# A change to a kernel

A Trainium2 kernel in raw Bass. Each change is traced through the code before it is run; then its result is given, and at the end why.

## The inputs

From the reference program:

~~~python
D_MODEL = 1024
BATCH = 1
SEQ = 512
DEPTH = 2
CHUNK = 64
N_META = 16
META_PAD = CHUNK - N_META
N_A_LAYERS = DEPTH // 2
N_B_LAYERS = DEPTH - N_A_LAYERS
ROPE_THETA = 10000.0
NORM_EPS = 1e-6
NEG_INF = -1e30
RET_HEADS = 4
RET_QK_DIM = D_MODEL // RET_HEADS
RET_V_DIM = 2 * RET_QK_DIM
RET_QK_WIDTH = RET_HEADS * RET_QK_DIM
RET_VAL_WIDTH = RET_HEADS * RET_V_DIM
RET_IN_WIDTH = 2 * RET_QK_WIDTH + 2 * RET_VAL_WIDTH
SWA_HEAD_DIM = 64
SWA_Q_HEADS = D_MODEL // SWA_HEAD_DIM
SWA_KV_HEADS = 4
SWA_GROUP = SWA_Q_HEADS // SWA_KV_HEADS
SWA_WINDOW = 128
WINDOW_CHUNKS = SWA_WINDOW // CHUNK
KV_WIDTH = SWA_KV_HEADS * SWA_HEAD_DIM
N_GROUPS = 4
EXPERTS_PER_GROUP = 4
N_EXPERTS = N_GROUPS * EXPERTS_PER_GROUP
EXPERT_FF = 256
TOP_K_INNER = 2
kernel_name = "yoco_retention_swa_sink_hier_moe"
_drawn_inputs = setup_inputs
def setup_inputs(seed: int = 0) -> dict:
    key = jax.random.key(seed)
    ks = jax.random.split(key, 24)
    f32 = jnp.float32
    def nrm(k, shape, fan_in):
        return jax.random.normal(k, shape, f32) * (fan_in ** -0.5)
    def gain(k, shape):
        return 1.0 + 0.02 * jax.random.normal(k, shape, f32)
    return {
        "x": jax.random.normal(ks[0], (BATCH, SEQ, D_MODEL), f32),
        "meta_tokens": jax.random.normal(ks[1], (N_META, D_MODEL), f32),
        "ret_norm": gain(ks[2], (N_A_LAYERS, D_MODEL)),
        "ret_w_in": nrm(ks[3], (N_A_LAYERS, D_MODEL, RET_IN_WIDTH), D_MODEL),
        "ret_w_out": nrm(ks[4], (N_A_LAYERS, RET_VAL_WIDTH, D_MODEL), RET_VAL_WIDTH),
        "kv_norm": gain(ks[5], (D_MODEL,)),
        "kv_w": nrm(ks[6], (D_MODEL, 2 * KV_WIDTH), D_MODEL),
        "kv_b": 0.02 * jax.random.normal(ks[7], (2 * KV_WIDTH,), f32),
        "swa_norm": gain(ks[8], (N_B_LAYERS, D_MODEL)),
        "swa_w_q": nrm(ks[9], (N_B_LAYERS, D_MODEL, SWA_Q_HEADS * SWA_HEAD_DIM), D_MODEL),
        "swa_b_q": 0.02 * jax.random.normal(ks[10], (N_B_LAYERS, SWA_Q_HEADS * SWA_HEAD_DIM), f32),
        "swa_sinks": 0.5 * jax.random.normal(ks[11], (N_B_LAYERS, SWA_Q_HEADS), f32),
        "swa_w_o": nrm(ks[12], (N_B_LAYERS, SWA_Q_HEADS * SWA_HEAD_DIM, D_MODEL), SWA_Q_HEADS * SWA_HEAD_DIM),
        "swa_b_o": 0.02 * jax.random.normal(ks[13], (N_B_LAYERS, D_MODEL), f32),
        "moe_norm": gain(ks[14], (DEPTH, D_MODEL)),
        "moe_w_group": nrm(ks[15], (DEPTH, D_MODEL, N_GROUPS), D_MODEL),
        "moe_w_router": nrm(ks[16], (DEPTH, D_MODEL, N_EXPERTS), D_MODEL),
        "moe_w_gate": nrm(ks[17], (DEPTH, N_EXPERTS, D_MODEL, EXPERT_FF), D_MODEL),
        "moe_w_up": nrm(ks[18], (DEPTH, N_EXPERTS, D_MODEL, EXPERT_FF), D_MODEL),
        "moe_w_down": nrm(ks[19], (DEPTH, N_EXPERTS, EXPERT_FF, D_MODEL), EXPERT_FF),
        "final_norm": gain(ks[20], (D_MODEL,)),
    }
def setup_inputs(seed=0):
    import zlib
    import numpy as np
    out = dict(_drawn_inputs(seed))
    spreads = {}
    factors = {'kv_norm': 6.954,
     'swa_norm': 7.414,
     'swa_b_q': 5.684,
     'swa_sinks': 8.0,
     'final_norm': 8.7,
     'kv_b': 3.83,
     'swa_b_o': 8.0}
    for name, (base, spread) in spreads.items():
        noise = np.random.default_rng([zlib.crc32(name.encode()), seed]).standard_normal(out[name].shape)
        drawn = base * np.exp(spread * noise) if base else spread * noise
        out[name] = __import__('jax').numpy.asarray(drawn.astype(out[name].dtype))
    for name, factor in factors.items():
        out[name] = (out[name] * factor).astype(out[name].dtype)
    return out
~~~

## The kernel

This version passes the check below. Parts that the changes do not touch are left out, as marked.

~~~python
import numpy as np
from contextlib import ExitStack
import concourse.bass as bass
from concourse import mybir
D = 1024
KT = D // 128
SEQ, N_META, CHUNK = 512, 16, 64
POS = N_META + SEQ
NT = SEQ // 128
META = NT
HALF = POS // 2
HEADS, QK, VD = 4, 256, 512
SHORT = 2 * N_META
KV_HEADS, HD = 4, 64
GROUPS, PER_GROUP = 4, 4
EXPERTS = GROUPS * PER_GROUP
# ... lines 17 to 20 left out
RING = 3
W_SLOTS = 6
# ... lines 23 to 29 stand in the diff
        out.append([("single", singles + i) for i in range(4 - 2 * n)] + [("pair", pairs + i) for i in range(n)])
        pairs, singles = pairs + n, singles + 4 - 2 * n
    return out
PASSES = passes()
ROUNDS = len(PASSES)
SINGLES = EXPERTS * PAIR
SLOTS = EXPERTS * (PAIR + BLK)
# ... lines 37 to 39 left out
def last_use(slot):
    return max(pass_of("single", j) for j in range(slot, EXPERTS, W_SLOTS))
def width(kind):
    return PAIR if kind == "pair" else BLK
def row_groups(k):
    groups, at = [], 0
    for kind in ("single", "pair"):
        units = [j for name, j in PASSES[k] if name == kind]
        if units:
            w, first = width(kind), units[0] * width(kind) + (SINGLES if kind == "single" else 0)
            groups.append((slice(at, at + w * len(units)), slice(first, first + w * len(units))))
            at += w * len(units)
    return groups
# ... lines 53 to 65 stand in the diff
C_ID, C_ONE, C_512, C_TRI = 0, 128, 256, 384
C_REV, C_THR, C_VALID, C_NH, C_EPS, C_NUM, C_NUMB = (
    512, 516, 533, 538, 543, 544, 560)
# ... lines 69 to 75 stand in the diff
def tables():
    f = np.float32
    c = np.zeros((128, NCONST), f)
# ... lines 79 to 86 left out
    c[:, C_NUMB:C_NUMB + EXPERTS] = np.arange(EXPERTS) * BLK
    c[:, C_VALID:C_VALID + 5] = 1.0
    c[N_META:, C_VALID + META] = 0.0
# ... lines 90 to 95 stand in the diff
    r[:, 0:POS], r[:, POS:2 * POS] = np.cos(ang), np.sin(ang)
    lg = np.log1p(-np.exp2(-5.0 - np.arange(HEADS)))
    diff = np.arange(POS)[None, :] - np.arange(128)[:, None]
# ... lines 99 to 121 left out
class Fills:
    def __init__(self, full, free):
        self.full, self.free = full, free
        self.total = [0] * 8
        self.at = {}
    def phase(self, order, rounds=1):
        per = [sum(1 for _, b in order if b == k) for k in range(8)]
        seen = list(self.total)
        for name, b in order:
            assert name not in self.at, name
            self.at[name] = (b, seen[b], per[b])
            seen[b] += 1
        self.total = [self.total[k] + rounds * per[k] for k in range(8)]
        return list(self.total)
    def bank(self, name):
        return self.at[name][0]
# ... lines 138 to 141 left out
    def wait_full(self, eng, name, i=0):
        b, n, per = self.at[name]
        eng.wait_ge(self.full[b], i * per + (n + 1))
    def wait_read(self, eng, name, i=0):
        b, n, per = self.at[name]
        eng.wait_ge(self.free[b], i * per + (n + 1))
class Steps:
    def __init__(self, eng, sem):
        self.eng, self.sem, self.n, self.i, self.per, self.off = eng, sem, 0, None, 0, 0
    def rounds(self, i, per):
        self.i, self.per, self.off = i, per, 0
# ... lines 153 to 157 left out
    def done(self, ins):
        ins.then_inc(self.sem, 1)
        if self.i is None:
            self.n += 1
        else:
            self.off += 1
    def wait(self):
        self.eng.wait_ge(self.sem, self.count())
# ... lines 166 to 168 left out
def build(nc, a, out):
    F, I, R = mybir.dt.float32, mybir.dt.int32, mybir.dt.float32r
# ... lines 171 to 173 left out
    with ctx:
        def sem(name):
            return ctx.enter_context(nc.semaphore(name))
        def sb(name, shape, dt=F):
            return ctx.enter_context(nc.sbuf_tensor(name, shape, dt))
        def col0(t):
            return 0 if t == META else N_META + 128 * t
        def rows(t):
            return N_META if t == META else 128
        con = sb("con", [128, NCONST])
        ident, ones, mean512, tri = (con[:, c:c + 128] for c in (C_ID, C_ONE, C_512, C_TRI))
        gains = sb("gains", [128, 5, KT])
        G_RET, G_KV, G_SWA, G_MOE = 0, 1, 2, (3, 4)
# ... lines 187 to 192 stand in the diff
        token_i = sb("token_i", [128, 2, GATHERED], I)
        ps = ctx.enter_context(nc.psum_tensor("ps", [128, 8, 512], F))
# ... lines 195 to 199 left out
        with ExitStack() as first:
            ring, xT, arena, short = (first.enter_context(nc.sbuf_tensor(n, shape, F)) for n, shape in shared)
        ring_r, xT_r = (sb(n + "_r", shape, R) for n, shape in shared[:2])
# ... lines 203 to 226 left out
        ret_xn = cv(5, D)
# ... lines 228 to 234 left out
        qT, kT = cv(2, POS), cv(2, POS)
        VALUES = cv.at
        assert VALUES - ROPE == (KT + 2) * POS
        v_tm = cv(5, VD)
        s_first, s_t = cv(POS), cv(NT, 512)
        def key_rows(t):
            return 2 * SHORT if t == NT else 128
        def scores_of(t):
# ... lines 243 to 250 stand in the diff
        x_lo = xT_r
        y_hi = [x_hi, y_hi_b]
# ... lines 253 to 256 left out
        w_hi = [pieces(ring_r[:, 2]), pieces(w_hi_b[:, :])]
# ... lines 258 to 276 left out
        one_hot = [x.rearrange("p (t s) -> p t s", t=5) for x in hot_in]
# ... lines 278 to 284 left out
        xn = cv(5, D)
# ... lines 286 to 304 left out
        slot_rows = nc.dram_tensor("slot_rows", (SLOTS, D), F).ap()
        slot_out = nc.dram_tensor("slot_out", (LATE, D), F).ap()
        token_rows = nc.dram_tensor("token_rows", (POS, D), F).ap()
        full = [sem(f"bank_full{b}") for b in range(8)]
        free = [sem(f"bank_free{b}") for b in range(8)]
        fl = Fills(full, free)
        kv_in, o_in, q_in = sem("w_kv_in"), sem("w_o_in"), [sem(f"w_q_in{c}") for c in range(2)]
        x_in = [sem(f"x_in_{t}") for t in range(5)]
        piece_in = [[sem(f"w_piece_in{n}_{m}") for m in range(4)] for n in range(2)]
# ... lines 314 to 320 stand in the diff
        MOE_TILES = [[0, 1, META, 2, 3], [0, 1, 2, 3]]
        A, B, C, E = 0, 2, 4, 6
        def norm_plan(tag, tiles, pairs=4):
            fl.phase([(f"{tag}{t}", 2 * (n % pairs)) for n, t in enumerate(tiles)])
        norm_plan("n0_", TILES5)
        def head_plan(z, rounds):
# ... lines 327 to 337 stand in the diff
            fl.phase([(f"m{l}_{t}", 2 * (n % 2)) for n, t in enumerate(MOE_TILES[l])])
            fl.phase([(f"LT{l}_{t}", 4 + n % 2) for n, t in enumerate(MOE_TILES[l])])
            fl.phase([(f"LG{l}", 6), (f"RK{l}", 2)])
# ... lines 341 to 373 left out
        def pair(b):
            return ps[:, b:b + 2, 0:HALF]
        def halves(ap):
            return ap.rearrange("p (g c) -> p g c", g=2)
        def sigs(names, tag):
            return {n: sem(f"{n}{tag}") for n in names.split()}
        nrm = {k: sigs("sq_done var_done rstd_done xn_done", k) for k in ("_r", "_m0", "_s", "_m1", "_f")}
        q_ready, k_ready, gt_done, squared, y_ready, wo_used = (sem(n) for n in (
# ... lines 382 to 385 left out
        hot_ready, tokens_made, tokens_read, rows_stored = (sem(n) for n in (
# ... lines 387 to 389 left out
        gu_again, down_again = sem("gate_up_again_in"), sem("down_again_in")
# ... lines 391 to 406 left out
        W_KV, W_Q, W_O = 1, (2, 0), 1
        w_kv, w_q, w_o = by_row(ring[:, W_KV]), [by_row(ring[:, c]) for c in W_Q], by_row(ring[:, W_O])
# ... lines 409 to 419 left out
        QK_, V_C, G_ = 0, 1, 2
        def head_of(z, i):
            return {"a": 0, "r": i + 1, "s": HEADS - 1}[z]
        def piece_number(z, i, c, m):
            return i * 12 + (12 + 4 * c + m + 1) if z == "r" else 12 * head_of(z, i) + 4 * c + m + 1
# ... lines 425 to 454 left out
        G44, FIRST, SHIFT = POSN, GF, PL
# ... lines 456 to 485 left out
        def outputs_read(eng, n):
            for m in range(4):
                b, at, _ = fl.at[f"O{m}a"]
                per = fl.at[f"O{m}r"][2]
                eng.wait_ge(free[b], n * per + (at + 1))
# ... lines 491 to 504 left out
        def load_gate_up(eng, arrived, l, j, e, **when):
# ... lines 506 to 513 left out
        def _(sp):
# ... lines 515 to 560 left out
            def experts(l, beside=lambda k: None):
# ... lines 562 to 571 left out
                sp.wait_ge(mo[l]["scattered"], 16 * 2 * (5 - l))
                gate_up_weights(l, ROWS_SLOT, e, cond=wanted)
                down_weights(l, ROWS_SLOT, e, cond=wanted)
                chosen = {}
# ... lines 576 to 590 left out
            def chunk_used(n):
                return lambda: out_chunk_used(sp, n)
            first_weights(0, {4: chunk_used(2), 3: lambda: None, 0: chunk_used(3)})
# ... lines 594 to 601 stand in the diff
                                     (qb, a["swa_b_q"][0].partition_broadcast(128)),
                                     (bo, a["swa_b_o"][0].partition_broadcast(128))):
# ... lines 604 to 610 stand in the diff
            first_weights(1, {3: lambda: fl.wait_full(sp, f"Qa{NT - 1}"), 0: lambda: fl.wait_full(sp, f"Qb{NT - 1}"),
                              1: lambda: fl.wait_full(sp, f"WO{NT - 1}")})
            experts(1)
            for j in range(2):
                sp.wait_ge(mo[1][f"y_out{j}"], results_stored(ROUNDS - 2 - j))
            sp.dma_start(fin_g, a["final_norm"].partition_broadcast(128)).then_inc(fin_in, 16)
            for t in range(NT):
                sp.wait_ge(fin_done, t + 1)
                sp.dma_start(out[0, 128 * t:128 * t + 128, :], fo[:, t, :]).then_inc(s_out, 16)
            sp.wait_ge(s_out, 16 * NT)
        @block.tensor
        def _(pe):
            mm = nc.tensor.matmul
            def transposed(tag, tiles, src, sig, only=None):
                for n, t in enumerate(tiles):
# ... lines 626 to 629 left out
                    pe.wait_ge(sig["xn_done"], n + 1)
# ... lines 631 to 656 left out
            def first_queries():
                for m, name in enumerate(("Q1a", "Q2a")):
                    pe.wait_ge(lo_made, piece_number("a", 0, QK_, m))
# ... lines 660 to 665 left out
            def columns(bank, r):
                return ps[0:r, bank, :].rearrange("p (m c) -> p m c", m=4)
            def head_mean(name, total, i):
                b = fl.bank(name)
                fl.wait_free(pe, name, i)
                for g in range(2):
                    last = mm(ps[:, b + g, 0:HALF], mean512, total[:, HALF * g:HALF * g + HALF], start=True, stop=True)
                last.then_inc(full[b], 1)
            def head(z, i):
                if z == "a":
                    first_queries()
                for m, name in enumerate(("Q1", "Q2", "K1", "K2")):
                    if z == "a" and m < 2:
# ... lines 679 to 697 stand in the diff
                        for k in range(KT):
                            weights = w_hi[0][:, :, k, :], w_lo[1][:, :, k, :]
# ... lines 700 to 708 left out
                hd = head_of(z, i)
                pe.wait_ge(q_ready, hd * 2 + 2)
                pe.wait_ge(k_ready, hd * 2 + 2)
# ... lines 712 to 736 left out
                for m in range(4):
                    b = fl.bank(f"O{m}{z}")
                    fl.wait_free(pe, f"O{m}{z}", i)
                    for g in range(2):
                        lo, hi = HALF * g, HALF * g + HALF
                        tiles = [t for t in range(NT + 1) if 128 * t < hi]
# ... lines 743 to 752 left out
            for hf in range(2):
                groups = [(f"W{hf}_01", (0, 1)), (f"W{hf}_23", (2, 3)), (f"W{hf}_4", (META,))]
                for c in range(2):
# ... lines 756 to 758 left out
                    pe.wait_ge(y_split, HEADS if hf or c else HEADS - 1)
                    pe.wait_ge(lo_made, out_piece_number(n, 3))
                    for name, tiles in groups:
# ... lines 762 to 764 left out
                        for g, t in enumerate(tiles):
                            at = slice(col0(t), col0(t) + rows(t))
                            for k in range(KT):
                                weights = w_hi[n % 2][:, :, k, :], w_lo[1 - n % 2][:, :, k, :]
                                ends = c == 0 and k == 0, c == 1 and k == KT - 1
                                if t == META:
                                    last = short_product(columns(b + g, SHORT + N_META), y_short[:, KT * c + k, :], weights, *ends)
# ... lines 772 to 780 stand in the diff
                            pe.wait_ge(sq_summed, HEADS)
                            head_mean("VARt", sq_sum, 0)
                    if c == 0:
                        last.then_inc(wo_used, 1)
            def experts(l):
                m, tiles = mo[l], MOE_TILES[l]
# ... lines 787 to 806 left out
                def constant_products(n):
                    for _ in range(n):
                        mm(ps[:, B_YB, :], ident, con[:, 0:512], start=True, stop=True)
# ... lines 810 to 821 left out
                def tokens_of(k):
                    pe.wait_ge(hot_ready, GATHERED * l + k + 1)
                    for i, t in enumerate(tiles):
                        last = mm(ps[:, B_TOKENS[k], 0:1], one_hot[k][0:rows(t), t, :], con[0:rows(t), C_TOKEN + t:C_TOKEN + t + 1],
                                  start=(i == 0), stop=(i == len(tiles) - 1))
# ... lines 827 to 835 stand in the diff
                        pe.wait_ge(rows_gathered[k], 16 * (l + 1))
                    else:
# ... lines 838 to 844 left out
                def gate_up(k):
                    b = gu_bank(k)
                    weights_arrived(pe, gu_in, gu_again, l, k)
                    round_read(pe, l, B_ROWS, k)
# ... lines 849 to 854 stand in the diff
                    last.then_inc(full[b], 1)
# ... lines 856 to 966 left out
            for t in range(NT):
                fl.wait_read(pe, f"QT{t}")
                for j in range(KV_HEADS):
                    for p in (2 * j, 2 * j + 1):
                        fl.wait_free(pe, f"S{t}_{p}")
                    for g in range(2):
                        for p in (2 * j, 2 * j + 1):
                            b, hd = fl.bank(f"S{t}_{p}"), head_pair(p)[g]
# ... lines 975 to 1022 left out
        def _(act):
            def squares(tiles, sig, junk, ready, only=None):
                for n, t in enumerate(tiles):
# ... lines 1026 to 1031 left out
                    nc.scalar.activation(junk[0:r], h[0:r, t, :], ACT.Square,
                                         accum_out=ss[0:r, t:t + 1]).then_inc(sig["sq_done"], 1)
            act.dma_start(h[0:N_META, META, :], a["meta_tokens"]).then_inc(x_in[META], 16)
            act.dma_start(con[:, :], a["t_con"]).then_inc(s_const, 16)
# ... lines 1036 to 1038 left out
            squares(TILES5, nrm["_r"], ret_junk, lambda t: act.wait_ge(x_in[t], 16))
            def hi_part(slot, to, m):
                nc.scalar.activation(w_hi[to][:, m], w_raw[slot][:, m], ACT.Copy).then_inc(hi_made, 1)
            for n, t in enumerate(TILES5):
                fl.wait_read(act, f"n0_{t}")
                c = slice(col0(t), col0(t) + rows(t))
                nc.scalar.activation(x_hi[:, :, c], xT[:, :, c], ACT.Copy).then_inc(x_hi_made, 1)
# ... lines 1046 to 1053 stand in the diff
                fl.wait_full(act, "VAR" + z, i)
                nc.scalar.activation(halves(rs), pair(b), ACT.Sqrt, bias=con[:, C_EPS:C_EPS + 1]).then_inc(free[b], 1)
            def head(z, i):
                def copy_outputs(m):
                    b = fl.bank(f"O{m}{z}")
                    fl.wait_full(act, f"O{m}{z}", i)
                    nc.scalar.activation(halves(o_fm[:, m, :]), pair(b), ACT.Copy).then_inc(free[b], 1)
                def clear_slots(j):
                    n, p = 2, SLOTS // (4 * HEADS)
                    dst = slot_rows.rearrange("(h j b p) c -> h j p b c", j=2, b=n, p=p)
                    dst = dst[1:][bass.ds(i, 1), j].rearrange("a p b c -> p (a b) c") if z == "r" else dst[head_of(z, i), j]
                    act.dma_start(dst, zero[0:p].unsqueeze(1).to_broadcast([p, n, D])).then_inc(s_zeroed, 16)
                for m, last in enumerate(("Q1", "Q2", "K1", "K2")):
                    fl.wait_full(act, last + z, i)
                    piece_arrived(act, z, i, V_C, m)
# ... lines 1069 to 1083 stand in the diff
                if z != "a":
                    deviation(z, i)
                    act.wait_ge(y_ready, i + 1 if z == "r" else HEADS - 1)
                clear_slots(1)
                for m in range(4):
                    fl.wait_full(act, f"G{m}{z}", i)
# ... lines 1090 to 1119 left out
            def experts(l, ready):
# ... lines 1121 to 1154 left out
                def hidden_of(k):
                    round_full(act, l, B_HID, k)
                    nc.scalar.activation(flat(hidT), ps[:, B_HID, 0:FF], ACT.Copy).then_inc(free[B_HID], 1)
                def results_of(k):
# ... lines 1159 to 1162 left out
                    nc.scalar.activation(yo[:, j, 0:512], ps[:, B_YA, :], ACT.Copy).then_inc(free[B_YA], 1)
# ... lines 1164 to 1167 left out
                    for place, dst in row_groups(k):
                        act.dma_start(slot_out[dst, :], yo[place, j, :]).then_inc(m[f"y_out{j}"], 16)
# ... lines 1170 to 1174 left out
                def tokens_of(k):
                    act.wait_ge(tokens_made, GATHERED * l + k + 1)
                    nc.scalar.activation(token_i[:, l, k:k + 1], ps[:, B_TOKENS[k], 0:1], ACT.Copy).then_inc(tokens_read, 1)
                def first_features():
                    round_full(act, l, B_ROWS, 0)
                    for c in range(KT):
                        last = nc.scalar.activation(xgT[:, 0, c, :], ps[:, c // 4, 128 * (c % 4):128 * (c % 4) + 128], ACT.Copy,
# ... lines 1182 to 1189 stand in the diff
                    if k > 1:
                        load_rows(k + 2)
# ... lines 1192 to 1194 left out
                    if k == 1:
                        act.wait_ge(m["scattered"], 16 * 2 * (5 - l))
# ... lines 1197 to 1205 left out
            def query_features(n, t):
# ... lines 1207 to 1211 left out
                for k in range(KT):
                    last = nc.scalar.activation(xT[:, k, c], ps[:, b + k // 4, 128 * (k % 4):128 * (k % 4) + 128], ACT.Copy,
                                                scale=gains[:, G_SWA, k:k + 1])
# ... lines 1215 to 1238 left out
            for t in range(NT):
                for g in range(2):
                    act.wait_ge(m_ready, 2 * t + g + 1)
                    for hd in range(8 * g, 8 * g + 8):
                        nc.scalar.activation(P[:, hd, :], P[:, hd, :], ACT.Exp, bias=nmx[:, hd:hd + 1],
                                             accum_out=sm[:, hd:hd + 1]).then_inc(p_exp, 1)
# ... lines 1245 to 1259 left out
            squares(MOE_TILES[1], nrm["_f"], next_junk, lambda t: act.wait_ge(mo[1]["gath_used"], t + 1))
        @block.vector
        def _(dve):
            V_ = nc.vector
            def low_x(n, t):
                c = slice(col0(t), col0(t) + rows(t))
                dve.wait_ge(x_hi_made, n + 1)
                V_.tensor_tensor(x_lo[:, :, c], xT[:, :, c], x_hi[:, :, c], ALU.subtract).then_inc(x_lo_made, 1)
            def norm_tile(sig, n, t, dst):
                r = rows(t)
                dve.wait_ge(sig["rstd_done"], n + 1)
                V_.tensor_scalar(dst[0:r, t, :], h[0:r, t, :], rstd[0:r, t:t + 1], None, ALU.mult)\
                    .then_inc(sig["xn_done"], 1)
# ... lines 1273 to 1276 left out
            def feature_major(tag, t, gain):
                b = fl.bank(f"{tag}{t}")
                fl.wait_full(dve, f"{tag}{t}")
                gained(xT, b, 0, gain, col0(t), rows(t))
# ... lines 1281 to 1287 stand in the diff
                    feature_major("n0_", TILES5[n - 1], G_RET)
                if n >= 2:
# ... lines 1290 to 1294 left out
            V_.tensor_copy(x_short[:, :, 0:SHORT], x_hi[:, :, POS - SHORT:POS]).then_inc(short_made, 1)
            V_.tensor_copy(x_short[:, :, SHORT:2 * SHORT], x_lo[:, :, POS - SHORT:POS]).then_inc(short_made, 1)
# ... lines 1297 to 1316 stand in the diff
                for m in range(4):
                    last = V_.tensor_tensor(o_fm[:, m, :], o_fm[:, m, :], rs, ALU.mult)
# ... lines 1319 to 1321 left out
                V_.scalar_tensor_tensor(dst, o_fm, 0.5, gate, ALU.mult, ALU.mult).then_inc(y_ready, 1)
                dve.wait_ge(y_ready, i + 1 if z == "r" else before[z] + 1)
            def split_y(hd, made):
# ... lines 1325 to 1328 left out
                step.done(V_.tensor_copy(y_short[:, k, 0:SHORT], hi[:, :, 0:SHORT]))
                step(V_.tensor_tensor(y_lo[:, k, :], yT[:, k, :], hi, ALU.subtract))
# ... lines 1331 to 1338 stand in the diff
                    V_.tensor_tensor(halves(tmp[0]), pair(bl), halves(rope_c), ALU.mult)
                    fl.wait_full(dve, hi + z, i)
                    step.done(V_.tensor_tensor(halves(tmp[1]), pair(bh), halves(rope_s), ALU.mult))
                    V_.tensor_tensor(halves(tmp[2]), pair(bh), halves(rope_c), ALU.mult).then_inc(free[bh], 1)
                    V_.tensor_tensor(halves(tmp[3]), pair(bl), halves(rope_s), ALU.mult).then_inc(free[bl], 1)
                    step.wait()
                    V_.tensor_tensor(dst[:, 0, :], tmp[0], tmp[1], ALU.subtract).then_inc(sig, 1)
                    fl.wait_read(dve, hi + z, i)
                    fl.wait_read(dve, lo + z, i)
# ... lines 1348 to 1354 stand in the diff
                dec_short = short[:, bass.ds(hd, 1), :].rearrange("p a c -> p (a c)") if z == "r" else short[:, hd, :]
                b = fl.bank("S0" + z)
                fl.wait_full(dve, "S0" + z, i)
                V_.tensor_tensor(halves(s_first), pair(b), halves(dec), ALU.mult).then_inc(free[b], 1)
# ... lines 1359 to 1372 left out
                for m in range(4):
                    b = fl.bank(f"G{m}{z}")
                    dve.wait_ge(gt_done, hd * 4 + (m + 1))
                    V_.scalar_tensor_tensor(halves(gate[:, m, :]), halves(gate[:, m, :]), 1.0, pair(b),
# ... lines 1377 to 1391 stand in the diff
            split_y(HEADS - 1, HEADS - 1)
# ... lines 1393 to 1412 left out
            def experts(l):
                m, tiles, nt = mo[l], MOE_TILES[l], 5 - l
# ... lines 1415 to 1433 left out
                def v(at, *shape):
                    return view(at, *shape)
# ... lines 1436 to 1492 left out
                first_place, in_pairs = v(FIRST, 2, 5), v(CMP + 16 * THRESH, 2, nt, 16)
# ... lines 1494 to 1496 left out
                for n in range(2):
# ... lines 1498 to 1517 stand in the diff
                step.done(V_.tensor_scalar(table[:, 0, :], eo, float(EXPERTS - 1), None, ALU.min))
# ... lines 1519 to 1525 stand in the diff
                step.done(V_.tensor_copy(span[:, 0, :], P0))
# ... lines 1527 to 1561 left out
                place = v(SLOT, 2, 5)
# ... lines 1563 to 1569 left out
                                      thr.unsqueeze(1).to_broadcast([128, 10, 18]), ALU.is_ge))
                step(V_.tensor_tensor(look, look, wt.unsqueeze(1).to_broadcast([128, 10, 18]), ALU.mult))
# ... lines 1572 to 1579 stand in the diff
                step(V_.tensor_reduce(xo, match, X, ALU.add))
                step.done(V_.tensor_tensor(dif, xo, eo, ALU.subtract))
                step.done(V_.tensor_scalar(table[:, 1, :], xo, float(EXPERTS - 1), None, ALU.min))
                step(V_.scalar_tensor_tensor(v(HB, 16), xo, float(EXPERTS), v(FREE, 16), ALU.is_lt, ALU.mult))
                step(V_.tensor_tensor(dif, dif, v(HB, 16), ALU.mult))
                step(V_.tensor_scalar(table[:, 3, :], dif, 0.0, None, ALU.not_equal))
# ... lines 1586 to 1591 stand in the diff
                V_.tensor_copy(slot_g[:, :, 0:nt], chosen(GF)).then_inc(m["gather_ready"], 1)
                def late_weights(n):
                    t = tiles[n]
                    r, hot = rows(t), late_hot[n % 2]
                    if n >= 2:
                        fl.wait_full(dve, f"OT{l}_{tiles[n - 2]}")
# ... lines 1598 to 1802 left out
        def _(pool):
            G = nc.gpsimd
# ... lines 1805 to 1817 left out
            def low_piece(slot, to, m, number):
                pool.wait_ge(hi_made, number)
                G.tensor_tensor(w_lo[slot][:, m], w_raw[slot][:, m], w_hi[to][:, m], ALU.subtract).then_inc(lo_made, 1)
# ... lines 1821 to 1831 left out
            def experts(l):
                m, tiles = mo[l], MOE_TILES[l]
                deviations(tiles, nrm[f"_m{l}"])
                def gather_rows(k):
                    pool.wait_ge(tokens_read, GATHERED * l + k + 1)
                    if k == 0:
                        pool.wait_ge(rows_stored, 16 * (5 * l + len(tiles)))
                    if k == 2:
# ... lines 1840 to 1858 stand in the diff
                    if l or k:
# ... lines 1860 to 1874 stand in the diff
                for t in TILES5[l:]:
                    r = rows(t)
# ... lines 1877 to 1887 left out
            for t in range(NT):
                pool.wait_ge(nrm["_s"]["xn_done"], t + 2)
                G.tensor_tensor(h[:, t, :], h[:, t, :], bo, ALU.add).then_inc(bo_added, 1)
            G.memset(flat(VX), 0.0).then_inc(VX_zero, 1)
            G.memset(kX[:, :, :, 0:128], 0.0).then_inc(k_padded, 1)
            for n, t in enumerate(TILES5):
                r = rows(t)
                fl.wait_read(pool, f"KV{t}")
                G.tensor_copy(V[0:r, t, :], kvs[0:r, n % 2, 256:512]).then_inc(V_ready, 1)
# ... lines 1897 to 1915 left out
    for hd in range(HEADS):
        qk = np.concatenate([w[:, QK * hd:QK * hd + QK], w[:, D + QK * hd:D + QK * hd + QK]], axis=1)
        vg = [w[:, 2 * D + n * HEADS * VD + VD * hd:2 * D + n * HEADS * VD + VD * hd + VD] for n in range(2)]
        heads.append(np.stack([_pieces(x) for x in (qk, *vg)]))
# ... lines 1920 to 1946 left out
~~~

## The check

Each version is built for the chip and then run in the instruction-level simulator with its race detector on. The run must end, and the outputs must be finite and agree with the reference within bounds. A version can fail by a data race, a semaphore race, a deadlock, NaN or inf, wrong values, a read of memory that it has not written, or a refusal by the build. The simulator fills memory that was never written with NaN and refuses most reads of bytes that still belong to an earlier tile.

## Change 1, to the kernel above

~~~diff
--- before.py
+++ after.py
@@ -23,7 +23,7 @@
 ROWS_SLOT = 5
 GUESSED = [0, 1, 2, 3, 4]
 GATHERED = 3
-PAIRS_IN_PASS = (2, 2, 0, 2, 1, 2, 2, 1, 0, 2, 2, 0)
+PAIRS_IN_PASS = (2, 1, 2, 1, 1, 2, 2, 1, 0, 2, 2, 0)
 def passes():
     out, pairs, singles = [], 0, 0
     for n in PAIRS_IN_PASS:
@@ -53,13 +53,12 @@
 def groups_until(k, first):
     return 16 * sum(len(row_groups(p)) for p in range(first, k + 1) if p % 2 == k % 2)
 def first_slot(k):
-    (_, slots), = row_groups(k)
-    return slots.start
+    return row_groups(k)[0][1].start
 def most_blocks(tokens):
     return max((2 * tokens + (BLK - 1) * m) // BLK for m in range(2, EXPERTS + 1))
 assert most_blocks(POS) <= 3 * EXPERTS and ROUNDS % 2 == 0
-assert PASSES[:2] == [[("pair", 2 * k + n) for n in range(2)] for k in range(2)]
-assert PASSES[2] == [("single", n) for n in range(4)] and PASSES[-1] == [("single", EXPERTS - 4 + n) for n in range(4)]
+assert PASSES[0] == [("pair", 0), ("pair", 1)] and PASSES[2] == [("pair", 3), ("pair", 4)]
+assert PASSES[1] == [("single", 0), ("single", 1), ("pair", 2)] and PASSES[-1] == [("single", EXPERTS - 4 + n) for n in range(4)]
 assert all(pass_of("pair", j) < pass_of("single", j) for j in range(EXPERTS))
 assert all(pass_of("single", j - W_SLOTS) < pass_of("pair", j) for j in range(W_SLOTS, EXPERTS))
 THRESH = (POS - 1) // BLK + 1
@@ -69,7 +68,8 @@
 C_IOTA = 576
 C_DECAY = C_IOTA + 128
 C_TOKEN = C_DECAY + HEADS * N_META
-NCONST = C_TOKEN + 5
+C_SECOND = C_TOKEN + 5
+NCONST = C_SECOND + 128
 ENC_D, ENC_H = 16384, 4096
 NRT = 2 * POS + HEADS * POS
 NST = 5 * 32 * 3 + 512
@@ -90,6 +90,8 @@
     c[:, C_NH:C_NH + 5] = -0.5
     c[:, C_EPS] = EPS
     c[:, C_TOKEN:C_TOKEN + 5] = np.arange(128)[:, None] + 128 * np.arange(5)[None, :]
+    for place, slots in row_groups(1):
+        c[:, C_SECOND + place.start:C_SECOND + place.stop] = np.arange(slots.start, slots.stop)
     r = np.zeros((128, NRT), f)
     inv = (f(10000.0) ** (-np.arange(128, dtype=f) / f(128))).astype(f)
     ang = np.arange(POS, dtype=f)[None, :] * inv[:, None]
@@ -187,6 +189,7 @@
         wr = sb("wr", [128, 2, KT, 20])
         h = sb("h", [128, 5, D])
         ss, var, rstd = sb("ss", [128, 5]), sb("var", [128, 5]), sb("rstd", [128, 5])
+        v_mean = sb("v_mean", [128, 5])
         e_of = sb("e_of", [128, 2, 4, EXPERTS], I)
         slot_i = sb("slot_i", [128, 2, 5], I)
         slot_g = sb("slot_g", [128, 2, 5], I)
@@ -243,8 +246,6 @@
             return s_first if t == 0 else s_t[:, t - 1, 0:POS - 128 * t]
         gate = cv(4, POS)
         o_fm, sq = cv(4, POS), cv(4, POS)
-        o_pairs = s_t.rearrange("p a b -> p (a b)")[:, 0:2 * POS].rearrange("p (a b) -> p a b", a=2)
-        last_pairs = kT
         sq_sum = sq[:, 2, :]
         rs = sq[:, 0, :]
         ret_junk = s_t.rearrange("p a b -> p (a b)")[:, 0:D]
@@ -314,7 +315,7 @@
         hi_made, lo_made, x_hi_made, x_lo_made, y_hi_made, y_split = (sem(n) for n in (
             "w_hi_made", "w_lo_made", "x_hi_made", "x_lo_made", "y_hi_made", "y_split"))
         short_made = sem("short_tile_made")
-        o_summed, sq_summed = sem("outputs_summed"), sem("squares_summed")
+        v_mean_done, sq_summed = sem("value_means_done"), sem("squares_summed")
         s_const, s_zero, s_zeroed, s_rt, s_gains = (sem(n) for n in (
             "const_in", "zero_made", "slots_zeroed", "ret_tables_in", "gains_in"))
         TILES5 = [META, 0, 1, 2, 3]
@@ -327,11 +328,11 @@
             names = ("Q1", "Q2", "K1", "K2", "MU", "V01", "V23", "V4", "S0", "S12", "S34", "VAR",
                      "G0", "G1", "G2", "G3", "O0", "O1", "O2", "O3")
             fl.phase([(x + z, (A, B, C, E)[n % 4]) for n, x in enumerate(names)
-                      if z != "a" or x not in ("MU", "VAR")], rounds)
+                      if x != "MU" and (z != "a" or x != "VAR")], rounds)
         head_plan("a", 1)
         head_plan("r", HEADS - 2)
         head_plan("s", 1)
-        fl.phase([("MUt", A), ("VARt", A), ("W0_01", B), ("W0_23", C), ("W0_4", E),
+        fl.phase([("VARt", A), ("W0_01", B), ("W0_23", C), ("W0_4", E),
                   ("W1_01", A), ("W1_23", B), ("W1_4", C)])
         t_blocks, t_blocks_end = {}, {}
         def moe_plan(l):
@@ -594,8 +595,6 @@
             def attention_loads(k):
                 if k == last_use(4) + 1:
                     sp.dma_start(ring[:, W_KV], a["w_kv"][0]).then_inc(kv_in, 16)
-                if k == last_use(3):
-                    sp.dma_start(ring[:, W_Q[0]], a["w_q"][0]).then_inc(q_in[0], 16)
                 if k == ROUNDS - 1:
                     for dst, src in ((stab, a["t_swa"]), (sink_b, a["swa_sinks"][0].partition_broadcast(128)),
                                      (kvb, a["kv_b"].partition_broadcast(128)),
@@ -604,7 +603,8 @@
                         sp.dma_start(dst, src).then_inc(s_swat, 16)
             experts(0, attention_loads)
             sp.wait_ge(mo[0]["gathered3"], 32)
-            sp.dma_start(ring[:, W_Q[1]], a["w_q"][1]).then_inc(q_in[1], 16)
+            for c in range(2):
+                sp.dma_start(ring[:, W_Q[c]], a["w_q"][c]).then_inc(q_in[c], 16)
             fl.wait_full(sp, f"KV{TILES5[-1]}")
             sp.dma_start(ring[:, W_O], a["w_o"][0]).then_inc(o_in, 16)
             sp.dma_start(flat(wo_b), a["w_o"][1]).then_inc(wo_b_in, 16)
@@ -679,19 +679,20 @@
                         continue
                     pe.wait_ge(lo_made, piece_number(z, i, QK_, m))
                     feature_major_product(name + z, i, m)
-                if z != "a":
-                    pe.wait_ge(o_summed, head_of(z, i))
-                    head_mean("MU" + z, o_pairs[:, 0, :], i)
-                pe.wait_ge(hi_made, piece_number(z, i, V_C, 3))
+                pe.wait_ge(hi_made, piece_number(z, i, V_C, 2))
                 for name, tiles in (("V01", (0, 1)), ("V23", (2, 3)), ("V4", (4,))):
                     b = fl.bank(name + z)
                     fl.wait_free(pe, name + z, i)
                     for g, t in enumerate(tiles):
                         c = slice(128 * t, 128 * t + 128)
                         if t == 0:
-                            for k in range(KT):
+                            for k, m in [(k, slice(0, 3)) for k in range(4)] + [(k, slice(3, 4)) for k in range(4)] + \
+                                    [(k, slice(0, 4)) for k in range(4, KT)]:
+                                if k == 0 and m.start:
+                                    pe.wait_ge(hi_made, piece_number(z, i, V_C, 3))
                                 for n, x in enumerate((x_hi, x_lo)):
-                                    mm(columns(b, 128), x[:, k, c], w_hi[0][:, :, k, :], start=(k == 0 and n == 0), stop=False)
+                                    mm(columns(b, 128)[:, m, :], x[:, k, c], w_hi[0][:, m, k, :],
+                                       start=(k == 0 and n == 0 and m.start == 0), stop=False)
                             pe.wait_ge(lo_made, piece_number(z, i, V_C, 3))
                             if z == "a":
                                 pe.wait_ge(short_made, 2)
@@ -772,9 +773,6 @@
                                 else:
                                     last = split_product(columns(b + g, rows(t)),
                                                          (y_hi[c][:, k, at], y_lo[:, KT * c + k, at]), weights, *ends)
-                            if n == 0 and t == 0:
-                                pe.wait_ge(o_summed, HEADS)
-                                head_mean("MUt", last_pairs[:, 0, :], 0)
                         if c == 1:
                             last.then_inc(full[b], 1)
                         elif name == "W0_01":
@@ -827,9 +825,7 @@
                     last.then_inc(tokens_made, 1)
                 constant_products(5)
                 tokens_of(0)
-                constant_products(3)
-                tokens_of(1)
-                constant_products(1)
+                constant_products(5)
                 all_read(pe, t_blocks[l])
                 def rows_to_features(k):
                     if k < GATHERED:
@@ -849,6 +845,8 @@
                     if k >= 2:
                         round_read(pe, l, b, k - 2)
                     for c in range(KT):
+                        if k == 0 and c == KT // 2:
+                            tokens_of(1)
                         for cols, j in tiles_of(k):
                             last = mm(ps[cols, b, :], xgT[:, k % 2, c, cols], by_row(gu(j))[:, c, :],
                                       start=(c == 0), stop=(c == KT - 1))
@@ -1046,8 +1044,15 @@
                 if n:
                     piece_arrived(act, "a", 0, QK_, n - 1)
                     hi_part(0, 0, n - 1)
+                if n == 1:
+                    act.wait_ge(nrm["_r"]["rstd_done"], 5)
+                    act.wait_ge(nrm["_r"]["xn_done"], 4)
+                    nc.scalar.activation(ret_xn[:, TILES5[4], :], h[:, TILES5[4], :], ACT.Copy,
+                                         scale=rstd[:, TILES5[4]:TILES5[4] + 1]).then_inc(nrm["_r"]["xn_done"], 1)
             def square_outputs(z, i):
-                fl.wait_read(act, "MU" + z, i)
+                outputs_read(act, i if z == "r" else HEADS - 2 if z == "s" else HEADS - 1)
+                if z != "t":
+                    act.wait_ge(k_ready, head_of(z, i) * 2 + 2)
                 nc.scalar.activation(flat(sq), flat(o_fm), ACT.Square).then_inc(squared, 1)
             def deviation(z, i):
                 b = fl.bank("VAR" + z)
@@ -1069,15 +1074,20 @@
                     hi_part(1, 0, m)
                 if z != "a":
                     square_outputs(z, i)
-                for name, t, n in (("V01", 0, 2), ("V23", 2, 2)):
+                for name, tiles in (("V01", (0, 1)), ("V23", (2, 3)), ("V4", (4,))):
+                    if name == "V4":
+                        clear_slots(0)
                     b = fl.bank(name + z)
                     fl.wait_full(act, name + z, i)
-                    nc.scalar.activation(v_tm[:, t:t + n, :], ps[:, b:b + 2, :], ACT.Copy).then_inc(free[b], 1)
-                clear_slots(0)
-                b = fl.bank("V4" + z)
-                fl.wait_full(act, "V4" + z, i)
-                r = key_rows(4)
-                nc.scalar.activation(v_tm[0:r, 4, :], ps[0:r, b, :], ACT.Copy).then_inc(free[b], 1)
+                    for g, t in enumerate(tiles):
+                        r = key_rows(t)
+                        nc.scalar.activation(v_tm[0:r, t, :], ps[0:r, b + g, :], ACT.Copy, scale=-1.0 / VD,
+                                             accum_out=v_mean[0:r, t:t + 1]).then_inc(v_mean_done, 1)
+                    for g, t in enumerate(tiles):
+                        r = key_rows(t)
+                        act.wait_ge(v_mean_done, head_of(z, i) * 5 + t + 1)
+                        last = nc.scalar.activation(v_tm[0:r, t, :], ps[0:r, b + g, :], ACT.Identity, bias=v_mean[0:r, t:t + 1])
+                    last.then_inc(free[b], 1)
                 for m in range(4):
                     piece_arrived(act, z, i, G_, m)
                     hi_part(0, 0, m)
@@ -1182,8 +1192,8 @@
                                                     scale=gains[:, G_MOE[l], c:c + 1])
                     last.then_inc(free[B_ROWS], 1)
                 tokens_of(0)
+                first_features()
                 tokens_of(1)
-                first_features()
                 tanh_of(0)
                 tokens_of(2)
                 for k in range(1, ROUNDS):
@@ -1281,7 +1291,8 @@
                 gained(xT, b, 1, gain, col0(t), rows(t)).then_inc(free[b], 1)
             V_.memset(zero, 0.0).then_inc(s_zero, 1)
             for n, t in enumerate(TILES5):
-                norm_tile(nrm["_r"], n, t, ret_xn)
+                if n < 4:
+                    norm_tile(nrm["_r"], n, t, ret_xn)
                 if n == 1:
                     dve.wait_ge(s_gains, 32)
                 if n:
@@ -1297,20 +1308,10 @@
             dve.wait_ge(s_rt, 16)
             step = Steps(dve, dsem["retention"])
             tmp = [sq[:, n, :] for n in range(4)]
-            def sum_outputs(hd, pairs):
-                outputs_read(dve, hd)
-                step(V_.tensor_tensor(pairs, o_fm[:, 0:2, :], o_fm[:, 2:4, :], ALU.add))
-                V_.tensor_tensor(pairs[:, 0, :], pairs[:, 0, :], pairs[:, 1, :], ALU.add).then_inc(o_summed, 1)
             def sum_squares(z, i):
                 dve.wait_ge(squared, i + 1 if z == "r" else {"s": HEADS - 1, "t": HEADS}[z])
                 step(V_.tensor_tensor(sq[:, 0:2, :], sq[:, 0:2, :], sq[:, 2:4, :], ALU.add))
                 V_.tensor_tensor(sq_sum, sq[:, 0, :], sq[:, 1, :], ALU.add).then_inc(sq_summed, 1)
-            def center(z, i):
-                fl.wait_full(dve, "MU" + z, i)
-                b = fl.bank("MU" + z)
-                for m in range(4):
-                    last = V_.tensor_tensor(halves(o_fm[:, m, :]), halves(o_fm[:, m, :]), pair(b), ALU.subtract)
-                last.then_inc(free[b], 1)
             def gated(z, i):
                 fl.wait_read(dve, "VAR" + z, i)
                 step(V_.reciprocal(rs, rs))
@@ -1331,8 +1332,6 @@
                 V_.tensor_copy(y_short[:, k, SHORT:SHORT + N_META], y_lo[:, k, 0:N_META]).then_inc(y_split, 1)
             def head(z, i):
                 hd = head_of(z, i)
-                if z != "a":
-                    sum_outputs(i if z == "r" else HEADS - 2, o_pairs)
                 for lo, hi, dst, sig in (("Q1", "Q2", qT, q_ready), ("K1", "K2", kT, k_ready)):
                     bl, bh = fl.bank(lo + z), fl.bank(hi + z)
                     fl.wait_full(dve, lo + z, i)
@@ -1348,7 +1347,6 @@
                     V_.tensor_tensor(dst[:, 1, :], tmp[2], tmp[3], ALU.add).then_inc(sig, 1)
                     dve.wait_ge(sig, hd * 2 + 2)
                 if z != "a":
-                    center(z, i)
                     sum_squares(z, i)
                 dec = decay[:, bass.ds(hd, 1), :].rearrange("p a c -> p (a c)") if z == "r" else decay[:, hd, :]
                 short = con[:, C_DECAY:C_DECAY + HEADS * N_META].rearrange("p (a c) -> p a c", a=HEADS)
@@ -1377,15 +1375,13 @@
                                             ALU.add, ALU.mult).then_inc(free[b], 1)
             head("a", 0)
             with dve.Fori(0, HEADS - 2) as i:
-                step.rounds(i, 6)
+                step.rounds(i, 5)
                 head("r", i)
             step.end(HEADS - 2)
             head("s", 0)
             fl.wait_full(dve, "G3s")
             for hd in range(HEADS // 2):
                 split_y(hd, hd + 1)
-            sum_outputs(HEADS - 1, last_pairs)
-            center("t", 0)
             sum_squares("t", 0)
             dve.wait_ge(s_zeroed, 32 * HEADS)
             gated("t", 0)
@@ -1498,20 +1494,20 @@
                     step.done(V_.tensor_reduce(first_place[:, n, 0:nt], in_pairs[:, n], X, ALU.add))
                 step.wait()
                 iota = con[:, C_IOTA:C_IOTA + 128]
-                def slots_of_pass(k, where):
+                def slots_of_pass(k, where, numbers):
                     for t in range(nt):
-                        step.done(V_.tensor_scalar(one_hot[k][:, t, :], iota, where[:, 0, t:t + 1], None, ALU.is_equal))
+                        step.done(V_.tensor_scalar(one_hot[k][:, t, :], numbers, where[:, 0, t:t + 1], None, ALU.is_equal))
                     step.wait()
                     for t in range(nt):
-                        last = V_.scalar_tensor_tensor(one_hot[k][:, t, :], iota, where[:, 1, t:t + 1], one_hot[k][:, t, :],
+                        last = V_.scalar_tensor_tensor(one_hot[k][:, t, :], numbers, where[:, 1, t:t + 1], one_hot[k][:, t, :],
                                                        ALU.is_equal, ALU.add)
                     last.then_inc(hot_ready, 1)
-                slots_of_pass(0, first_place)
+                slots_of_pass(0, first_place, iota)
                 eo, xo, dif, table = v(EO, 16), v(XO, 16), v(DIF, 16), v(ET, 4, 16)
                 step(V_.tensor_reduce(v(N_, 16), passed, X, ALU.add))
                 match = v(CMP, 16, 16)
                 shifted = v(SHIFT, 2, 5)
-                step.done(V_.tensor_scalar(shifted[:, :, 0:nt], first_place[:, :, 0:nt], -float(first_slot(1)), None, ALU.add))
+                step.done(V_.tensor_scalar(shifted[:, :, 0:nt], first_place[:, :, 0:nt], -float(first_slot(2)), None, ALU.add))
                 step(V_.tensor_tensor(match, each16(P1), c16(num, 16), ALU.is_le))
                 step(V_.tensor_reduce(eo, match, X, ALU.add))
                 step.done(V_.tensor_scalar(table[:, 2, :], eo, float(EXPERTS), None, ALU.is_lt))
@@ -1519,7 +1515,6 @@
                 step(V_.tensor_tensor(v(OWN, W_SLOTS), eo[:, 0:W_SLOTS], num[:, 0:W_SLOTS], ALU.not_equal))
                 step(V_.tensor_tensor(table[:, 2, 0:ROWS_SLOT], table[:, 2, 0:ROWS_SLOT], v(OWN, W_SLOTS)[:, 0:ROWS_SLOT], ALU.mult))
                 V_.tensor_copy(e_of[:, l, 0:3:2, :], table[:, 0:3:2, :]).then_inc(m["eb_ready"], 1)
-                slots_of_pass(1, shifted)
                 step(V_.scalar_tensor_tensor(v(S_, 16), v(D_, 16), -2.0, v(N_, 16), ALU.mult, ALU.add))
                 span = v(SPAN, 2, 16)
                 step(V_.tensor_tensor(v(OWN, 16), v(S_, 16), v(D_, 16), ALU.is_le))
@@ -1572,8 +1567,7 @@
                 step(V_.tensor_reduce(v(LOOK, 10), look, X, ALU.add))
                 step(V_.scalar_tensor_tensor(v(PLACE, 10), v(SLOT, 10), float(ENC_D), v(LOOK, 10), ALU.add, ALU.add))
                 V_.tensor_copy(slot_i[:, :, 0:nt], v(PLACE, 2, 5)[:, :, 0:nt]).then_inc(m["slot_ready"], 1)
-                step(V_.tensor_scalar(v(SHIFT, 10), v(PLACE, 10), -float(first_slot(2)), None, ALU.add))
-                slots_of_pass(2, shifted)
+                slots_of_pass(1, v(PLACE, 2, 5), con[:, C_SECOND:C_SECOND + 128])
                 step.done(V_.tensor_scalar(v(FREE, 16), v(CL, 16), -1.0, 1.0, ALU.mult, ALU.add))
                 step(V_.tensor_tensor(dif, xo, num, ALU.add))
                 step(V_.tensor_tensor(match, each16(v(IL, 16)), c16(dif, 16), ALU.is_le))
@@ -1586,6 +1580,8 @@
                 V_.tensor_copy(e_of[:, l, 1:4:2, :], table[:, 1:4:2, :]).then_inc(m["eb_ready"], 1)
                 def chosen(at):
                     return v(at, 2, 5)[:, :, 0:nt]
+                slots_of_pass(2, shifted, iota)
+                dve.wait_ge(hot_ready, GATHERED * (l + 1))
                 step.done(V_.tensor_scalar(v(PL, 10), v(PLACE, 10), -float(LATE), None, ALU.add))
                 step.done(V_.scalar_tensor_tensor(chosen(WE), chosen(PLACE), float(LATE), chosen(W1), ALU.is_lt, ALU.mult))
                 step(V_.scalar_tensor_tensor(chosen(GF), chosen(PLACE), float(LATE), chosen(PLACE), ALU.is_lt, ALU.mult))
@@ -1840,19 +1836,6 @@
                         round_full(pool, l, B_ROWS, 0)
                     G.indirect_dma_start(xg[:, k % 2, :], None, token_rows,
                                          bass.IndirectOffsetOnAxis(token_i[:, l, k:k + 1], 0)).then_inc(rows_gathered[k], 16)
-                gather_rows(0)
-                gather_rows(1)
-                pool.wait_ge(m["slot_ready"], 1)
-                if l == 0:
-                    pool.wait_ge(s_zeroed, 32 * HEADS)
-                for n, t in enumerate(tiles):
-                    if n == 2:
-                        gather_rows(2)
-                    r = rows(t)
-                    for c in range(2):
-                        G.indirect_dma_start(slot_rows, bass.IndirectOffsetOnAxis(slot_i[0:r, c, t:t + 1], 0),
-                                             xn[0:r, t, :], None).then_inc(m["scattered"], 16)
-                pool.wait_ge(m["eb_ready"], 2)
                 def single_of(j):
                     return number_of(pool, l, 1, j, EXPERTS - 1), number_of(pool, l, 3, j, 1)
                 def singles_weights(load, arrived, k, chosen):
@@ -1860,15 +1843,34 @@
                         singles_arrived(pool, arrived, l, k - 1)
                     for j, (e, differs) in chosen.items():
                         load(pool, arrived, l, j, e, cond=differs)
-                chosen = {}
-                for k in range(ROUNDS):
-                    behind, chosen = chosen, {j: single_of(j) for kind, j in PASSES[k] if kind == "pair"}
-                    if chosen:
+                chosen = [{}]
+                def singles_step(k):
+                    if k == 0:
+                        pool.wait_ge(m["eb_ready"], 2)
+                    behind = chosen.pop()
+                    chosen.append({j: single_of(j) for kind, j in PASSES[k] if kind == "pair"})
+                    if chosen[0]:
                         round_full(pool, l, gu_bank(k), k)
-                        singles_weights(load_gate_up, gu_again, k, chosen)
+                        singles_weights(load_gate_up, gu_again, k, chosen[0])
                     if behind:
                         round_full(pool, l, B_YB, k - 1)
                         singles_weights(load_down, down_again, k - 1, behind)
+                gather_rows(0)
+                pool.wait_ge(m["slot_ready"], 1)
+                if l == 0:
+                    pool.wait_ge(s_zeroed, 32 * HEADS)
+                for n, t in enumerate(tiles):
+                    if n == 1:
+                        gather_rows(1)
+                    if n == len(tiles) - 2:
+                        singles_step(0)
+                        gather_rows(2)
+                    r = rows(t)
+                    for c in range(2):
+                        G.indirect_dma_start(slot_rows, bass.IndirectOffsetOnAxis(slot_i[0:r, c, t:t + 1], 0),
+                                             xn[0:r, t, :], None).then_inc(m["scattered"], 16)
+                for k in range(1, ROUNDS):
+                    singles_step(k)
                 pool.wait_ge(m["gather_ready"], 1)
                 for j in range(2):
                     pool.wait_ge(m[f"y_out{j}"], results_stored(ROUNDS - 2 - j))
~~~

### Trace

**Step 1. Hunks in order.**
- `PAIRS_IN_PASS`, `first_slot`, asserts: pass contents change, pass 1 becomes mixed.
- `C_SECOND`: 128 more constant columns, filled from `row_groups(1)`.
- `v_mean` added; `o_pairs`, `last_pairs`, `o_summed` dropped; `v_mean_done` added.
- Bank plan: `MU` and `MUt` gone.
- SP: `w_q[0]` loaded after `experts(0)`.
- PE: mean products gone; V tile 0 is split by piece; `tokens_of(1)` sits inside `gate_up(0)`.
- ACT: one `ret_xn` tile; `square_outputs` waits; V copies centred in two activations; token order.
- DVE: `sum_outputs` and `center` gone, rounds 6 to 5; passes 1 and 2 swap their source of places.
- Pool: weight step 0 moves into the scatter loop.

**Step 2. Do the passes still cover everything?** The tuple sums to 16 pairs. Singles per pass are 0,2,0,2,2,0,0,2,4,0,0,4, also 16. The passes are p0 p1; s0 s1 p2; p3 p4; s2 s3 p5; s4 s5 p6; p7 p8; p9 p10; s6 s7 p11; s8-11; p12 p13; p14 p15; s12-15. Tightest for pair before single: s0 in 1 against p0 in 0, s11 in 8 against p11 in 7. For `j - W_SLOTS`: p6 in 4 after s0 in 1, p12 in 9 after s6 in 7, p15 in 10 after s9 in 8. The asserts hold. `groups_until` counts both groups of passes 1 and 3 by length; the body of `results_stored` is left out.

**Step 3. Pass 1 numbers.** Singles start at 1024, so places 0-63 hold 1024-1087; pair 2 gives places 64-127 the slots 128-191. `where` is `v(PLACE, 2, 5)`, which the removed line also used with `-first_slot(2)` for singles, so it carries real slot numbers. The comparison is exact in fp32 at this size. Pass 2 is pairs 3 and 4, slots 192-319, and `first_slot(2)` is 192, so `shifted` against `iota` gives 0-127.

**Step 4. Does `shifted` survive until pass 2?** It lives at `SHIFT`, which is `PL`, and is now read after the second `eb_ready`. Printed lines write `v(PL, 10)` only after `slots_of_pass(2, ...)`, and `dve.wait_ge(hot_ready, GATHERED * (l + 1))` orders that write behind the last read. With l=0 that is 3, with l=1 it is 6, matching three increments per layer. Lines 1527 to 1561 are left out.

**Step 5. The split V product.** The first three pieces at k=0, n=0 carry `start=True`, clearing the whole 2 KiB bank's bits, as the Trainium skill's "PSUM — Partial Sum Buffer" states. Piece 3 then arrives with `start=False` onto clear bits and overwrites, then adds. The order is k 0-3 on pieces 0-2, k 0-3 on piece 3, k 4-7 on all: every (piece, k) once. The wait for hi piece 3 precedes its first read.

**Step 6. Is centring V equal to centring O?** O is linear in V, and the removed mean ran over the 512 value columns; -1/512 times the row sum gives the negative mean, and `Identity` with that bias subtracts it. Tile 4's 64 rows include hi and lo products; each is centred separately, which stays linear. Its rows equal the old `key_rows(4)`. The accumulator is read as a bias by the same engine, a hazard the skill's VectorE page warns of. Here `act.wait_ge(v_mean_done, head_of(z, i) * 5 + t + 1)` holds it: head 0 waits 1..5, head 1 6..10, head 3 ends at 20, five increments each. That wait also orders the two writes to `v_tm`. The bank is freed by the last Identity, after both tiles.

**Step 7. Waits lost with `MU`.** ACT used `wait_read MU` to protect `sq`, which also holds rope's `tmp`. Now `k_ready` at 2·head+2 means the second K write finished, after every read of `tmp`. The DVE next touches `sq` in `sum_squares`, behind `squared`. `o_fm` is written by ACT itself; `outputs_read` waits its own copies. Bank A has 4 uses per round now; with n=0, 2, 3 the formula `n*per + at + 1` gives base+4, base+12, base+16, the right totals for a, after r, after s. B and C use 5; E uses 4 in a and 5 in r, also consistent. For "t", the K rope of the last head was already waited for.

Could DVE rope now overwrite `sq` too early? The last outside accesses to `sq` are the PE's read in `VAR` and ACT's write; `gated` waits `wait_read VAR` first. `qT` and `kT` are written behind Q and K full, which follow the previous head's PE reads in order. One `step` vanished per round, so 6 becoming 5 agrees.

**Step 8. Norm tile on ACT.** At n=1 ACT waits `rstd_done` 5 and `xn_done` 4. The fourth comes from DVE at n=3. Before it, DVE at n=2 does feature work on tile 1, and the low part in the left-out lines appears to need only early `x_hi_made`, which ACT has given. ACT then raises 5, which PE's fifth transpose wants. No cycle, and the increments are ordered.

**Step 9. `w_q[0]` later.** `last_use(3)` is pass 11 before and after (slots 3, 9, 15). The old load stood inside `experts(0)`; the new one is later on the same queue, after all those waits and `gathered3`. It is only safer.

**Step 10. Pool, PE, ACT cycle?** Pool gathers 0, scatters the first tile, then `gather_rows(1)` wants `tokens_read` 2. That needs PE halfway through `gate_up(0)`, which needs features 0 from gather 0 and `hot_ready` 2, raised after `slot_ready`. ACT now runs `first_features` before `tokens_of(1)`, matching PE. Step 0 waits `eb_ready` 2 and `gate_up(0)`; neither needs the remaining scatters on printed lines. ACT's `scattered` wait at k=1 comes after its `tokens_of(2)`, so gather 2 can proceed. Singles 0 and 1 in pass 1 get gate/up weights from step 0, and their down weights from step 1 after `gate_up(1)` and round 0's results. `chosen.pop()` then `append` reproduces the old `behind` handover.

**Step 11. Bank of `tokens_of(1)`.** Its `start=True` falls inside an open group. If `B_TOKENS[1]` were `gu_bank(0)`, the accumulation would be lost. The definition is left out. `B_HID`, a Y bank or `gu_bank(1)` would be safe, since ACT reads tokens before `tanh_of(0)` and gather 1 depends on that read. The homes of `one_hot[1]` and `one_hot[2]`, written later now, are likewise unseen.

**Step 12. Space and operands.** The growth is 512 bytes plus `v_mean`, small; the total cannot be formed. ACT reading PSUM with a per-partition bias is legal.

**Step 13. Weighing.** No printed line yields a fault. The riskiest new access is the `v_mean` bias read, closed by the `v_mean_done` wait; next is ACT's square into `sq`, closed by `k_ready`. What remains is the token bank, scratch lifetimes and space. The forecast is a pass.

Verdict before the run: it passes the check (chance of passing: 74 in 100).

### Result

The version passed the check. It also gave the right result on a Trainium2 chip.

## Why change 1 passed

A near version failed with a data race:

~~~text
RaceCondition: Single-core race (core 0)
WRITE(arena) without proper synchronization with prior op READ(arena) which is DVE instruction #312, but this WRITE is only synchronized with DVE instructions through #311.
[cut]
~~~

From that version to this one:

~~~diff
--- before.py
+++ after.py
@@ -1582,4 +1582,5 @@
                     return v(at, 2, 5)[:, :, 0:nt]
                 slots_of_pass(2, shifted, iota)
+                dve.wait_ge(hot_ready, GATHERED * (l + 1))
                 step.done(V_.tensor_scalar(v(PL, 10), v(PLACE, 10), -float(LATE), None, ALU.add))
                 step.done(V_.scalar_tensor_tensor(chosen(WE), chosen(PLACE), float(LATE), chosen(W1), ALU.is_lt, ALU.mult))
~~~

The easiest place to break is the reuse of scratch behind the moved `slots_of_pass(2, shifted, iota)`. `G44, FIRST, SHIFT = POSN, GF, PL` makes `shifted` and `v(PL, 10)` the same bytes. Inside `slots_of_pass`, `step.wait()` covers only the `is_equal` instructions. The `scalar_tensor_tensor` loop that follows reads `where[:, 1, t:t + 1]`, and only its last instruction signals, on `hot_ready`. The next printed instruction writes `v(PL, 10)`. `dve.wait_ge(hot_ready, GATHERED * (l + 1))` holds it back: 3 for layer 0, 6 for layer 1.

The near version differs by that line alone. Its message names a WRITE(arena) synchronized through #311 and a READ(arena) at #312. Likely #312 is the first of those `scalar_tensor_tensor` reads and the write is the `PL` one; the message does not name lines.

In the earlier kernel the call stood before further `step` waits, such as those around `dif` and `match`, which covered the older DVE reads.

The deciding rule comes from the message: a Vector write over bytes an earlier Vector instruction reads needs a wait. The Trainium skill's VectorE page measures stale reads only for read-after-write, so whether the near version harms a chip is not run. This version did run on a chip, with the right result.

The trace in hindsight. The forecast was right, and step 4 decided it: `SHIFT` is `PL`, with the `hot_ready` wait at 3 and 6. Step 8 is false in "feature work on tile 1": at n=2 the code takes `TILES5[n - 1]`, which is token tile 0. Its no-cycle finding stands. The other counts hold on recounting: 16 pairs and 16 singles, slots 1024-1087 and 128-191, bank A 4 uses per round, `v_mean_done` ending at 20. Steps 4, 8, 11 and 12 rested partly on left-out lines; the pass settles the home of `B_TOKENS[1]`, the `one_hot` lifetimes and the space for this build.

To carry over. When a call whose last reads signal only their own semaphore is moved next to a write of aliased scratch, check that the write waits for that semaphore or for a later step of the same engine, or follows an explicit drain, because the step waits inside the call do not cover those reads.
